# Square output projections and second FFN matmuls rewritten as seven-product block multiplication, with new placement of the residual, attention and FFN buffers

A Trainium2 kernel in Tile, reviewed for correctness before it was run.

## The reference

~~~python
import math
import jax, jax.numpy as jnp
from jax import lax
import numpy as np
D_MODEL = 1024
BATCH = 1
SEQ = 512
DEPTH = 2
N_MIXERS = 2
N_A_LAYERS = (DEPTH + 1) // 2
N_B_LAYERS = DEPTH // 2
DIL_CONFIGS = ((128, 1), (512, 4), (2048, 16))
N_GROUPS = len(DIL_CONFIGS)
A_HEADS = 8
A_HEAD_DIM = 128
A_WIDTH = A_HEADS * A_HEAD_DIM
A_QKV_COLS = 3 * N_GROUPS * A_WIDTH
B_HEADS = 8
Q_LORA = 256
KV_LORA = 128
NOPE_DIM = 128
ROPE_DIM = 64
V_DIM = 128
QK_DIM = NOPE_DIM + ROPE_DIM
B_IN_COLS = Q_LORA + KV_LORA + ROPE_DIM
D_FF = 4 * D_MODEL
ROPE_THETA = 10000.0
EPS = 1e-6
Q_BLOCK = 128
NEG_FILL = -1e30
kernel_name = "hybrid_dilated_mla_encoder"
def rms_norm(x, gain):
    xf = x.astype(jnp.float32)
    y = xf * lax.rsqrt(jnp.mean(xf * xf, axis=-1, keepdims=True) + EPS)
    return (y * gain.astype(jnp.float32)).astype(x.dtype)
def rope(x, seq_len):
    d = x.shape[-1]
    pos = jnp.arange(seq_len, dtype=jnp.float32)
    freqs = ROPE_THETA ** (-jnp.arange(0, d, 2, dtype=jnp.float32) / d)
    ang = pos[:, None] * freqs[None, :]
    cos = jnp.concatenate([jnp.cos(ang), jnp.cos(ang)], -1)[:, None, :]
    sin = jnp.concatenate([jnp.sin(ang), jnp.sin(ang)], -1)[:, None, :]
    xf = x.astype(jnp.float32)
    x1, x2 = xf[..., : d // 2], xf[..., d // 2:]
    rot = jnp.concatenate([-x2, x1], -1)
    return (xf * cos + rot * sin).astype(x.dtype)
def dilated_group(q, k, v, window, dilation):
    B, S, H, dh = q.shape
    half = window // (2 * dilation)
    span = dilation * half
    s_pad = -(-S // span) * span
    L = s_pad // dilation
    nb = L // half
    scale = 1.0 / math.sqrt(dh)
    def strided(t, extra):
        t = jnp.pad(t, ((0, 0), (0, s_pad - S), (0, 0), (0, 0))).reshape(B, L, dilation, H, dh)
        return jnp.pad(t, ((0, 0), (extra, extra), (0, 0), (0, 0), (0, 0)))
    qs = strided(q, 0).reshape(B, nb, half, dilation, H, dh).transpose(1, 0, 2, 3, 4, 5)
    ks = strided(k, half)
    vs = strided(v, half)
    qi = jnp.arange(half)[:, None]
    kj = jnp.arange(3 * half)[None, :]
    res = jnp.arange(dilation)[:, None, None]
    band = jnp.abs(qi + half - kj) <= half
    def block(args):
        n, qb = args
        kb = lax.dynamic_slice_in_dim(ks, n * half, 3 * half, axis=1)
        vb = lax.dynamic_slice_in_dim(vs, n * half, 3 * half, axis=1)
        m_k = (n - 1) * half + kj
        pos_k = m_k[None] * dilation + res
        valid = band[None] & (m_k[None] >= 0) & (pos_k < S)
        s = jnp.einsum('bqchd,bkchd->bchqk', qb, kb).astype(jnp.float32) * scale
        s = jnp.where(valid[None, :, None], s, NEG_FILL)
        mx = jnp.max(s, axis=-1, keepdims=True)
        p = jnp.exp(s - mx)
        den = jnp.sum(p, axis=-1)
        o = jnp.einsum('bchqk,bkchd->bqchd', p.astype(vb.dtype), vb).astype(jnp.float32)
        o = o / den.transpose(0, 3, 1, 2)[..., None]
        lse = (mx[..., 0] + jnp.log(den)).transpose(0, 3, 1, 2)
        return o, lse
    o, lse = lax.map(block, (jnp.arange(nb), qs))
    o = o.transpose(1, 0, 2, 3, 4, 5).reshape(B, s_pad, H, dh)[:, :S]
    lse = lse.transpose(1, 0, 2, 3, 4).reshape(B, s_pad, H)[:, :S]
    return o, lse
def dilated_mixer(h, w_qkv, q_gain, k_gain, w_o):
    B, S, _ = h.shape
    qkv = (h @ w_qkv).reshape(B, S, 3, N_GROUPS, A_HEADS, A_HEAD_DIM)
    outs, lses = [], []
    for g, (window, dil) in enumerate(DIL_CONFIGS):
        q = rope(rms_norm(qkv[:, :, 0, g], q_gain[g]), S)
        k = rope(rms_norm(qkv[:, :, 1, g], k_gain[g]), S)
        v = qkv[:, :, 2, g]
        o, lse = dilated_group(q, k, v, window, dil)
        outs.append(o)
        lses.append(lse)
    wts = jax.nn.softmax(jnp.stack(lses, 0), axis=0)
    o = wts[0][..., None] * outs[0]
    for g in range(1, N_GROUPS):
        o = o + wts[g][..., None] * outs[g]
    return o.reshape(B, S, A_WIDTH).astype(h.dtype) @ w_o
def mla_mixer(h, w_in, q_a_gain, w_qb, kv_a_gain, w_kvb, q_gain, k_gain, w_o):
    B, S, _ = h.shape
    lat = h @ w_in
    c_q = lat[..., :Q_LORA]
    c_kv = lat[..., Q_LORA:Q_LORA + KV_LORA]
    k_rope = lat[..., Q_LORA + KV_LORA:]
    q = (rms_norm(c_q, q_a_gain) @ w_qb).reshape(B, S, B_HEADS, QK_DIM)
    kv = (rms_norm(c_kv, kv_a_gain) @ w_kvb).reshape(B, S, B_HEADS, NOPE_DIM + V_DIM)
    k_nope, v = kv[..., :NOPE_DIM], kv[..., NOPE_DIM:]
    k = jnp.concatenate(
        [k_nope, jnp.broadcast_to(k_rope[:, :, None, :], (B, S, B_HEADS, ROPE_DIM))], -1)
    q = rms_norm(q, q_gain)
    k = rms_norm(k, k_gain)
    q = jnp.concatenate([q[..., :NOPE_DIM], rope(q[..., NOPE_DIM:], S)], -1)
    k = jnp.concatenate([k[..., :NOPE_DIM], rope(k[..., NOPE_DIM:], S)], -1)
    scale = 1.0 / math.sqrt(QK_DIM)
    nblk = S // Q_BLOCK
    qb = q.reshape(B, nblk, Q_BLOCK, B_HEADS, QK_DIM).transpose(1, 0, 2, 3, 4)
    def attend(qblk):
        s = jnp.einsum('bqhd,bkhd->bhqk', qblk, k).astype(jnp.float32) * scale
        p = jax.nn.softmax(s, axis=-1)
        return jnp.einsum('bhqk,bkhd->bqhd', p.astype(v.dtype), v)
    o = lax.map(attend, qb)
    o = o.transpose(1, 0, 2, 3, 4).reshape(B, S, B_HEADS * V_DIM)
    return o @ w_o
def sq_relu_mlp(h, w1, w2):
    a = jax.nn.relu(h @ w1)
    return (a * a) @ w2
def setup_inputs(seed: int = 0) -> dict:
    key = jax.random.key(seed)
    ks = jax.random.split(key, 16)
    def w(k, shape, fan_in):
        return jax.random.normal(k, shape, jnp.float32) * (fan_in ** -0.5)
    def gain(k, shape):
        return 1.0 + 0.05 * jax.random.normal(k, shape, jnp.float32)
    return {
        "x": jax.random.normal(ks[0], (BATCH, SEQ, D_MODEL), jnp.float32),
        "norm_mix": gain(ks[1], (DEPTH, D_MODEL)),
        "norm_ffn": gain(ks[2], (DEPTH, D_MODEL)),
        "a_w_qkv": w(ks[3], (N_A_LAYERS, D_MODEL, A_QKV_COLS), D_MODEL),
        "a_q_gain": gain(ks[4], (N_A_LAYERS, N_GROUPS, A_HEAD_DIM)),
        "a_k_gain": gain(ks[5], (N_A_LAYERS, N_GROUPS, A_HEAD_DIM)),
        "a_w_o": w(ks[6], (N_A_LAYERS, A_WIDTH, D_MODEL), A_WIDTH),
        "b_w_in": w(ks[7], (N_B_LAYERS, D_MODEL, B_IN_COLS), D_MODEL),
        "b_q_a_gain": gain(ks[8], (N_B_LAYERS, Q_LORA)),
        "b_w_qb": w(ks[9], (N_B_LAYERS, Q_LORA, B_HEADS * QK_DIM), Q_LORA),
        "b_kv_a_gain": gain(ks[10], (N_B_LAYERS, KV_LORA)),
        "b_w_kvb": w(ks[11], (N_B_LAYERS, KV_LORA, B_HEADS * (NOPE_DIM + V_DIM)), KV_LORA),
        "b_q_gain": gain(ks[12], (N_B_LAYERS, QK_DIM)),
        "b_k_gain": gain(ks[13], (N_B_LAYERS, QK_DIM)),
        "b_w_o": w(ks[14], (N_B_LAYERS, B_HEADS * V_DIM, D_MODEL), B_HEADS * V_DIM),
        "ffn_w1": w(jax.random.fold_in(ks[15], 0), (DEPTH, D_MODEL, D_FF), D_MODEL),
        "ffn_w2": w(jax.random.fold_in(ks[15], 1), (DEPTH, D_FF, D_MODEL), D_FF),
    }
def reference(x, norm_mix, norm_ffn, a_w_qkv, a_q_gain, a_k_gain, a_w_o,
              b_w_in, b_q_a_gain, b_w_qb, b_kv_a_gain, b_w_kvb, b_q_gain, b_k_gain, b_w_o,
              ffn_w1, ffn_w2):
    for i in range(DEPTH):
        h = rms_norm(x, norm_mix[i])
        j = i // N_MIXERS
        if i % N_MIXERS == 0:
            y = dilated_mixer(h, a_w_qkv[j], a_q_gain[j], a_k_gain[j], a_w_o[j])
        else:
            y = mla_mixer(h, b_w_in[j], b_q_a_gain[j], b_w_qb[j], b_kv_a_gain[j],
                          b_w_kvb[j], b_q_gain[j], b_k_gain[j], b_w_o[j])
        x = x + y
        h = rms_norm(x, norm_ffn[i])
        x = x + sq_relu_mlp(h, ffn_w1[i], ffn_w2[i])
    return x
_drawn_inputs = setup_inputs
def setup_inputs(seed=0):
    import zlib
    import numpy as np
    out = dict(_drawn_inputs(seed))
    spreads = {}
    factors = {'norm_mix': 3.711,
     'a_q_gain': 8.0,
     'a_k_gain': 8.0,
     'b_q_a_gain': 8.0,
     'b_kv_a_gain': 4.39,
     'b_q_gain': 8.0,
     'b_k_gain': 8.0}
    for name, (base, spread) in spreads.items():
        noise = np.random.default_rng([zlib.crc32(name.encode()), seed]).standard_normal(out[name].shape)
        drawn = base * np.exp(spread * noise) if base else spread * noise
        out[name] = __import__('jax').numpy.asarray(drawn.astype(out[name].dtype))
    for name, factor in factors.items():
        out[name] = (out[name] * factor).astype(out[name].dtype)
    return out
~~~

## The kernel before

This version passed the check below.

Parts that the change does not touch are left out, as marked.

~~~python
import math
from contextlib import ExitStack
import numpy as np
import concourse.bass as bass
import concourse.tile as tile
from concourse import mybir
from concourse._compat import with_exitstack
F32 = mybir.dt.float32
F32R = mybir.dt.float32r
AF = mybir.ActivationFunctionType
ALU = mybir.AluOpType
AX = mybir.AxisListType
PSUM = bass.MemoryType.PSUM
P = 128
S = 512
NT = S // P
D = 1024
KD = D // P
NG = 3
HA = 8
HB = 8
DH = 128
QL, KVL, RD = 256, 128, 64
QKD = DH + RD
DFF = 4096
EPS = 1e-6
THETA = 10000.0
NEG = -1e30
SCALE_A = 1.0 / math.sqrt(DH)
SCALE_B = 1.0 / math.sqrt(QKD)
SEG_A = [128, 64, 192, 0]
SEG_B = [448, 256, 384, 320]
C_ID = 0
C_COSB = C_ID + P
C_SINB = C_COSB + NT * 32
C_COSA = C_SINB + NT * 32
C_SINA = C_COSA + NT * 64
# ... lines 38 to 40 left out
C_SEL = C_M0 + NT * 256
# ... lines 42 to 44 left out
C_ALL = C_I4 + 4
C_KEEP = C_COSA
# ... lines 47 to 70 left out
def encoder_kernel(ctx: ExitStack, tc: tile.TileContext, x, norm_mix, norm_ffn, a_w_qkv, a_q_gain, a_k_gain,
# ... lines 72 to 74 left out
    V, A, G, PE = nc.vector, nc.scalar, nc.gpsimd, nc.tensor
# ... lines 76 to 81 left out
    cpool = ctx.enter_context(tc.tile_pool(name="cpool", bufs=1))
    big = ctx.enter_context(tc.tile_pool(name="big", bufs=1))
    wp = ctx.enter_context(tc.tile_pool(name="wp", bufs=4))
    gp = ctx.enter_context(tc.tile_pool(name="gp", bufs=1))
    st = ctx.enter_context(tc.tile_pool(name="st", bufs=6))
    acc_p = ctx.enter_context(tc.tile_pool(name="acc_p", bufs=4, space=PSUM))
    tp_p = ctx.enter_context(tc.tile_pool(name="tp_p", bufs=2, space=PSUM))
    sc_p = ctx.enter_context(tc.tile_pool(name="sc_p", bufs=2, space=PSUM))
    ck = cpool.tile([P, C_KEEP], F32, name="ck")
    ident = ck[:, C_ID:C_ID + P]
    nhalf = cpool.tile([P, 8], F32, name="nhalf")
    V.memset(nhalf, -0.5)
    warm = cpool.tile([P, 1], F32, name="warm")
# ... lines 95 to 97 left out
    def rstd_of(ss, n, dim, name):
        v = st.tile([P, 8], F32, tag="rs_v", name=nm("rs_v"))
        G.tensor_scalar(v[:, :n], ss, 1.0 / dim, EPS, op0=ALU.mult, op1=ALU.add)
        r = st.tile([P, 8], F32, tag=name, name=nm(name))
# ... lines 102 to 104 left out
    def load_raw(src, nk, dims, n):
        raw = wp.tile([P, 2, 512], F32, tag="raw", name=nm("raw"), bufs=3)
# ... lines 107 to 114 left out
    def load_unit(src, nk, dims, n, key=None):
        raw = early.pop(key) if key in early else load_raw(src, nk, dims, n)
        hi = wp.tile([P, 2, 512], F32R, tag="whi", name=nm("whi"))
        lo = wp.tile([P, 2, 512], F32R, tag="wlo", name=nm("wlo"))
# ... lines 119 to 121 left out
    def run_block(units, groups, n, mm, evac, outs=NT, name=None, halves=1):
        accs = [acc_p.tile([P, 512], F32, tag="acc", name=nm("acc")) for _ in range(outs)]
# ... lines 124 to 126 left out
        for gi, g in enumerate(groups):
# ... lines 128 to 145 left out
            kt0 = nkt
    def act_stationary(hT, n):
        def mm(r, kt, hi, lo, hv):
            ah = hT[:, kt, 0, r * P:(r + 1) * P]
            al = hT[:, kt, 1, r * P:(r + 1) * P]
            sl = slice(0, n)
            return [(ah, hi[:, :n], sl), (ah, lo[:, :n], sl), (al, hi[:, :n], sl)]
        return mm
    def w_units(w, n0, n):
        v = w.rearrange("(k p) c -> p k c", p=P)
        return [(v[:, k:k + 2, n0:n0 + n], 2, None) for k in range(0, v.shape[1], 2)]
    def norm_tile(r, src, gain_b, hT, pool, xn_bufs=2, xn_tag="xn"):
        ss = st.tile([P, 8], F32, tag="nss", name=nm("nss"))
        xn = pool.tile([P, D], F32, tag=xn_tag, name=nm("xn"), bufs=xn_bufs)
# ... lines 160 to 162 left out
        for half in range(2):
            tp = tp_p.tile([P, 512], F32, tag="tp", name=nm("tp"))
# ... lines 165 to 171 left out
    def gain_table(src, n, name):
        t = gp.tile([P, D], F32, tag="gain", name=nm(name))
        nc.sync.dma_start(t[:, :n], src.partition_broadcast(P))
        return t
    def new_hT():
        return big.tile([P, KD, 2, S], F32R, tag="hT", name=nm("hT"))
    hT = new_hT()
    x16 = ctx.enter_context(tc.tile_pool(name="x16", bufs=1))
# ... lines 180 to 183 left out
    oT = x16.tile([P, HA, S], F32, tag="x16", name="oT")
    with tc.tile_pool(name="apool", bufs=1, reuse_waits="tile") as ap_, \
            tc.tile_pool(name="aw", bufs=2, reuse_waits="tile") as aw, \
            tc.tile_pool(name="adram", bufs=2, space=bass.MemoryType.DRAM) as ad:
        xts = [aw.tile([P, D], F32, tag="vt", name=nm("xt")) for r in range(2)]
        xts += [ap_.tile([P, D], F32, tag=f"P0{r}", name=nm("xt")) for r in range(2)]
# ... lines 190 to 194 left out
        ca = ap_.tile([P, C_ALL - C_KEEP], F32, name="ca")
        gqk = ap_.tile([P, 2, NG * DH], F32, name="gqk")
# ... lines 197 to 218 left out
        nsinA = ap_.tile([P, NT, 64], F32, name="nsinA")
        V.tensor_scalar(nsinA, sinA, -1.0, None, op0=ALU.mult)
        cosg, sing = {}, {}
        def tables(g):
            eng = V if g == 0 else G
            cg = ap_.tile([P, NT, 2, DH], F32, name=f"cosg{g}")
            sg = ap_.tile([P, NT, 2, DH], F32, name=f"sing{g}")
# ... lines 226 to 231 left out
        def qk_block(b, g, Pt, stats, first):
            qkT = aw.tile([P, 4, S], F32, tag="qkT", name=nm("qkT"))
            def evac(r, acc):
                a4 = acc.rearrange("p (c d) -> p c d", c=4)
                a5 = acc.rearrange("p (t h d) -> p t h d", t=2, h=2)
                ss = st.tile([P, 8], F32, tag="qss", name=nm("qss"))
                junk = aw.tile([P, P], F32, tag="junk", name=nm("junk"), bufs=1)
                for c in range(4):
                    A.activation(junk, a4[:, c], AF.Square, accum_out=ss[:, c:c + 1])
                t1 = aw.tile([P, 4, DH], F32, tag="t1", name=nm("t1"))
                t2 = aw.tile([P, 4, DH], F32, tag="t2", name=nm("t2"))
# ... lines 243 to 253 left out
                tp = tp_p.tile([P, 512], F32, tag="tp", name=nm("tp"))
# ... lines 255 to 265 left out
            for h in range(2):
                qT, kT = qkT[:, h], qkT[:, 2 + h]
                for part in range(2 if g == 0 else 1):
                    sc = sc_p.tile([P, 512], F32, tag="sc", name=nm("sc"))
# ... lines 270 to 283 left out
                    else:
# ... lines 285 to 289 left out
                        mk = (m1 if g == 1 else m2).unsqueeze(1).broadcast_to([P, NT, P])
                        V.tensor_tensor(pv, sv, mk, op=ALU.add)
                        cols = range(NT)
                    c0, c1 = cols[0], cols[-1] + 1
                    V.tensor_reduce(m[:, g, h, c0:c1], pv, axis=AX.X, op=ALU.max)
                    V.tensor_scalar(nb[:, g, h, c0:c1], m[:, g, h, c0:c1], -SCALE_A, None, op0=ALU.mult)
                    for c in cols:
                        A.activation(pt[:, c], pt[:, c], AF.Exp, bias=nb[:, g, h, c:c + 1], scale=SCALE_A,
                                     accum_out=den[:, g, h, c:c + 1])
        def v_block(b, h, vd):
            vt = aw.tile([P, NT, NG, DH], F32, tag="vt", name=nm("vt"))
            def evac(r, acc):
                A.activation(vt[:, r], acc[:, :384].rearrange("p (g d) -> p g d", g=NG), AF.Copy)
            units = [(w7[:, k:k + 2, 2, :, 2 * b + h, :], 2, NG) for k in range(0, KD, 2)]
            run_block(units, [1] * 4, 384, act_stationary(hT, 384), evac)
            nc.sync.dma_start(vd.rearrange("(m r) d -> m r d", r=NT), vt[:, :, 0, :])
            return vt
        def merge(stats, Pt, both):
            m, den, _ = stats
            xsel = aw.tile([P, 16, 32], F32, tag="xsel", name=nm("xsel"), bufs=1)
            for s_, t in enumerate((m, den)):
                V.tensor_tensor(xsel[:, 8 * s_:8 * s_ + 8], t[:, 0].rearrange("p h i -> p (h i)").unsqueeze(2)
                                .broadcast_to([P, 8, 32]), sel.unsqueeze(1).broadcast_to([P, 8, 32]), op=ALU.mult)
            ps = sc_p.tile([P, 512], F32, tag="sc", name=nm("scm"))
            xs = xsel.rearrange("p (s i) j -> p s (i j)", s=4)
            for s_ in range(4):
                PE.matmul(ps[:, 4 * s_:4 * s_ + 4], lhsT=xs[:, s_], rhs=r4, start=True, stop=True)
            V.tensor_copy(m[:, 0], ps[:, 0:8].rearrange("p (h r) -> p h r", h=2))
            V.tensor_copy(den[:, 0], ps[:, 8:16].rearrange("p (h r) -> p h r", h=2))
            mx = st.tile([P, 2, NT], F32, tag="mx", name=nm("mx"), bufs=2)
            e = st.tile([P, NG, 2 * NT], F32, tag="me", name=nm("me"), bufs=2)
            w = st.tile([P, NG, 2 * NT], F32, tag="mw", name=nm("mw"), bufs=2)
# ... lines 322 to 324 left out
            V.tensor_tensor(e, mf, mx.rearrange("p h i -> p (h i)").unsqueeze(1).broadcast_to([P, NG, 8]),
                            op=ALU.subtract)
            A.activation(e, e, AF.Exp, scale=SCALE_A)
            V.tensor_tensor(w, e, den.rearrange("p g h i -> p g (h i)"), op=ALU.mult)
            V.tensor_tensor(w[:, 0], w[:, 0], w[:, 1], op=ALU.add)
            V.tensor_tensor(w[:, 0], w[:, 0], w[:, 2], op=ALU.add)
            V.reciprocal(w[:, 1], w[:, 0])
            V.tensor_tensor(e, e, w[:, 1].unsqueeze(1).broadcast_to([P, NG, 8]), op=ALU.mult)
# ... lines 333 to 338 left out
            ps2 = sc_p.tile([P, 512], F32, tag="sc", name=nm("scm"))
            for h in range(2):
                PE.matmul(ps2[:, 4 * h:4 * h + 4], lhsT=xs2[:, h], rhs=i4, start=True, stop=True)
            V.tensor_copy(e[:, 0], ps2[:, 0:8])
            ev = e.rearrange("p g (h i) -> p g h i", h=2)
# ... lines 344 to 347 left out
        def pv(b, h, Pt, vt, v0n, v0c):
            pts = []
            for g in (1, 2):
                tp = tp_p.tile([P, 512], F32, tag="tp", name=nm("tp"))
                for r in range(NT):
                    transpose(tp[:, r * P:(r + 1) * P], Pt[g][h][:, r])
                pT = aw.tile([P, 512], F32, tag="pT", name=nm("pT"), bufs=4)
                V.tensor_copy(pT, tp)
                pts.append(pT)
            for part in range(2):
                tp = tp_p.tile([P, 512], F32, tag="tp", name=nm("tp"))
                for i in range(NT):
                    transpose(tp[:, i * P:(i + 1) * P], Pt[0][h][:, i, part * P:(part + 1) * P])
                pT = aw.tile([P, 512], F32, tag="pT", name=nm("pT"), bufs=4)
                A.activation(pT.rearrange("p (i r j) -> p i r j", i=NT, r=NT),
                             tp.rearrange("p (i j r) -> p i r j", i=NT, r=NT), AF.Copy)
                pts.append(pT)
            o = sc_p.tile([P, 512], F32, tag="sc", name=nm("sco"))
            ov = o.rearrange("p (r m) -> p r m", r=NT)
            for r in range(NT):
                for g in (1, 2):
                    PE.matmul(o[:, r * P:(r + 1) * P], lhsT=vt[:, r, g], rhs=pts[g - 1][:, r * P:(r + 1) * P],
                              start=(r == 0 and g == 1), stop=False, skip_group_check=True)
            for i in range(NT):
                for part, vv in ((0, v0n), (1, v0c)):
                    PE.matmul(ov[:, :, 32 * i:32 * i + 32], lhsT=vv[:, i], rhs=pts[2 + part][:, i * P:(i + 1) * P],
                              start=False, stop=(i == NT - 1 and part == 1), skip_group_check=True)
            V.tensor_copy(oT[:, 2 * b + h], o)
        for b in range(HA // 2):
            Pt = [[ap_.tile([P, NT, 256 if g == 0 else P], F32, tag=f"P{g}{h}", name=nm("P")) for h in range(2)]
                  for g in range(NG)]
            stats = [st.tile([P, NG, 2, NT], F32, tag=f"stat{j}", name=nm("stat"), bufs=2) for j in range(3)]
            def qk_all():
                for g in range(NG):
                    if b == 0:
                        tables(g)
                    qk_block(b, g, Pt, stats, b == 0 and g == 0)
            def v_all(h):
                vd = ad.tile([S, DH], F32, tag="vd", name=nm("vd"), bufs=2)
                vt = v_block(b, h, vd)
                v0n = ap_.tile([P, NT, DH], F32, tag="v0n", name=nm("v0n"), bufs=2)
                v0c = ap_.tile([P, NT, DH], F32, tag="v0c", name=nm("v0c"), bufs=2)
                nc.sync.dma_start(v0n, vd.rearrange("(i p) d -> p i d", p=P))
                for i in range(NT):
                    for s_, off in ((0, SEG_A[i]), (1, SEG_B[i])):
                        nc.sync.dma_start(v0c[64 * s_:64 * s_ + 64, i], vd[off:off + 64, :])
                return vt, v0n, v0c
            last = b == HA // 2 - 1
            if last:
                vs = [v_all(0)]
                qk_all()
                merge(stats, Pt, True)
                vs.append(v_all(1))
                oA = new_hT()
            else:
                qk_all()
                vs = [v_all(0), v_all(1)]
                merge(stats, Pt, False)
            for h in range(2):
                pv(b, h, Pt, *vs[h])
    def project(oT_hl, w, resid, gain_src, hT_n, pool, g_name, base=None):
        gain = gain_table(gain_src, D, g_name)
        for c in range(2):
            def evac(r, acc, c=c):
                cs = slice(512 * c, 512 * c + 512)
                V.tensor_tensor(resid[:, r, cs], (resid[:, r] if base is None else base[r])[:, cs], acc, op=ALU.add)
                if c == 1:
                    norm_tile(r, resid[:, r], gain, hT_n, pool)
            run_block(w_units(w, 512 * c, 512), [1, 1, 1, 1] if c == 0 else [4], 512, act_stationary(oT_hl, 512), evac)
    def mlp(w1, w2, hT_m, resid, pool, done):
        for half in range(2):
            a2 = pool.tile([P, 16, 2, S], F32R, tag="a2", name=nm("a2"))
            for grp in range(4):
                c0 = (half * 4 + grp) * 512
                first = half == 0 and grp == 0
                def mm(o, kt, hi, lo, hv, n=256 if first else 512):
                    wh, wl = hi[:, o * P:(o + 1) * P], lo[:, o * P:(o + 1) * P]
                    sl = slice(hv * n, hv * n + n)
                    hh, hl = hT_m[:, kt, 0, sl], hT_m[:, kt, 1, sl]
                    return [(wh, hh, sl), (wh, hl, sl), (wl, hh, sl)]
                def evac(o, acc, grp=grp):
                    f = grp * 4 + o
                    rl = pool.tile([P, D], F32, tag="rl", name=nm("rl"), bufs=2)[:, 0:S]
                    A.activation(rl, acc, AF.Relu)
                    A.activation(a2[:, f, 0], rl, AF.Square)
                    V.tensor_tensor(rl, rl, rl, op=ALU.mult)
                    V.tensor_tensor(a2[:, f, 1], rl, a2[:, f, 0].bitcast(F32), op=ALU.subtract)
                run_block(w_units(w1, c0, 512), [4] if first else [1] * 4, 512, mm, evac, halves=2 if first else 1)
            for c in range(2):
                def evac(r, acc, c=c):
                    sl = resid[:, r, 512 * c:512 * c + 512]
                    V.tensor_tensor(sl, sl, acc, op=ALU.add)
                    if half == 1:
                        done(r, c)
                run_block(w_units(w2[2048 * half:2048 * half + 2048, :], 512 * c, 512),
                          [1] * 4 + [4] if half == 1 and c == 1 else [1] * 8, 512, act_stationary(a2, 512), evac)
    resid = None
    h1p = tc.tile_pool(name="h1p", bufs=1, reuse_waits="tile")
    h1 = h1p.__enter__()
    hT = h1.tile([P, KD, 2, S], F32R, name="hT_f0")
    with tc.tile_pool(name="mo", bufs=1, reuse_waits="tile") as mo:
        for h in range(HA):
            A.activation(oA[:, h, 0], oT[:, h], AF.Copy)
            V.tensor_tensor(oA[:, h, 1], oT[:, h], oA[:, h, 0].bitcast(F32), op=ALU.subtract)
        resid = x16.tile([P, NT, D], F32, tag="x16", name="resid")
        xs = [mo.tile([P, D], F32, name=f"xs{r}") for r in range(NT)]
        for r in range(NT):
            nc.sync.dma_start(xs[r], x_v[:, r, :])
        project(oA, a_w_o[0], resid, norm_ffn[0:1, :].rearrange("o d -> (o d)"), hT, mo, "g_ffn0", xs)
    with tc.tile_pool(name="mlp0", bufs=1, reuse_waits="tile") as mp:
        state = {}
        def done0(r, c):
            if c == 0:
                return
            if r == 0:
                state["g"] = gain_table(norm_mix[1:2, :].rearrange("o d -> (o d)"), D, "g_mix1")
                state["hT"] = new_hT()
            norm_tile(r, resid[:, r], state["g"], state["hT"], mp, xn_bufs=2, xn_tag="rl")
        mlp(ffn_w1[0], ffn_w2[0], hT, resid, mp, done0)
    h1p.__exit__(None, None, None)
    hT = state["hT"]
    if True:
        with tc.tile_pool(name="bpool", bufs=1, reuse_waits="tile") as bp, \
                tc.tile_pool(name="bw", bufs=2, reuse_waits="tile") as bw:
            cosB = ck[:, C_COSB:C_SINB].rearrange("p (r d) -> p r d", r=NT)
            sinB = ck[:, C_SINB:C_COSA].rearrange("p (r d) -> p r d", r=NT)
            gl = gp.tile([P, D], F32, tag="gain", name="gl")
            nc.sync.dma_start(gl[:, 0:QL], b_q_a_gain[0].partition_broadcast(P))
            nc.sync.dma_start(gl[:, QL:QL + KVL], b_kv_a_gain[0].partition_broadcast(P))
            gr = bp.tile([P, 2, RD], F32, name="gr")
            gn = bp.tile([P, 2], F32, name="gn")
            for t, src in enumerate((b_q_gain, b_k_gain)):
                nc.sync.dma_start(gr[:, t], src[0, DH:QKD].partition_broadcast(P))
                nc.sync.dma_start(gn[:, t:t + 1], src[0, 0:DH].unsqueeze(1))
            cgB = bp.tile([P, NT, 2, RD], F32, name="cgB")
            sgB = bp.tile([P, NT, 2, RD], F32, name="sgB")
            for t in range(2):
                for hf in range(2):
                    gb = gr[:, t, hf * 32:hf * 32 + 32].unsqueeze(1).broadcast_to([P, NT, 32])
                    G.tensor_tensor(cgB[:, :, t, hf * 32:hf * 32 + 32], cosB, gb, op=ALU.mult)
                    G.tensor_tensor(sgB[:, :, t, hf * 32:hf * 32 + 32], sinB, gb, op=ALU.mult)
            G.tensor_scalar(sgB[:, :, :, 32:64], sgB[:, :, :, 32:64], -1.0, None, op0=ALU.mult)
            cT = bp.tile([P, 3, 2, S], F32R, name="cT")
            krr = bp.tile([P, NT, RD], F32, name="krr")
            ssr = bp.tile([P, NT], F32, name="ssr")
            def evac_lat(r, acc):
                junk = bw.tile([P, QL], F32, tag="junkb", name=nm("junkb"), bufs=1)
                ss = st.tile([P, 8], F32, tag="lss", name=nm("lss"))
                A.activation(junk, acc[:, 0:QL], AF.Square, accum_out=ss[:, 0:1])
                A.activation(junk[:, 0:KVL], acc[:, QL:QL + KVL], AF.Square, accum_out=ss[:, 1:2])
                A.activation(junk[:, 0:RD], acc[:, 384:448], AF.Square, accum_out=ssr[:, r:r + 1])
                v = st.tile([P, 8], F32, tag="rs_v", name=nm("rs_v"))
                G.tensor_scalar(v[:, 0:1], ss[:, 0:1], 1.0 / QL, EPS, op0=ALU.mult, op1=ALU.add)
                G.tensor_scalar(v[:, 1:2], ss[:, 1:2], 1.0 / KVL, EPS, op0=ALU.mult, op1=ALU.add)
                rs = st.tile([P, 8], F32, tag="lrs", name=nm("lrs"))
                G.tensor_tensor(rs[:, 0:2], v[:, 0:2], nhalf[:, 0:2], op=ALU.pow)
                cn = bw.tile([P, QL + KVL], F32, tag="cn", name=nm("cn"))
                V.scalar_tensor_tensor(cn[:, 0:QL], acc[:, 0:QL], rs[:, 0:1], gl[:, 0:QL], op0=ALU.mult, op1=ALU.mult)
                V.scalar_tensor_tensor(cn[:, QL:384], acc[:, QL:384], rs[:, 1:2], gl[:, QL:384], op0=ALU.mult,
                                       op1=ALU.mult)
                t2 = bw.tile([P, RD], F32, tag="kr2", name=nm("kr2"), bufs=1)
                V.tensor_tensor(krr[:, r], acc[:, 384:448], cgB[:, r, 1], op=ALU.mult)
                V.tensor_tensor(t2[:, 0:32], acc[:, 416:448], sgB[:, r, 1, 32:64], op=ALU.mult)
                V.tensor_tensor(t2[:, 32:64], acc[:, 384:416], sgB[:, r, 1, 0:32], op=ALU.mult)
                G.tensor_tensor(krr[:, r], krr[:, r], t2, op=ALU.add)
                tp = tp_p.tile([P, 512], F32, tag="tp", name=nm("tp"))
                for j in range(3):
                    transpose(tp[:, j * P:(j + 1) * P], cn[:, j * P:(j + 1) * P])
                tv = tp[:, :384].rearrange("p (k t) -> p k t", k=3)
                hi, lo = cT[:, :, 0, r * P:(r + 1) * P], cT[:, :, 1, r * P:(r + 1) * P]
                A.activation(hi, tv, AF.Copy)
                V.tensor_tensor(lo, tv, hi.bitcast(F32), op=ALU.subtract)
            wq = b_w_qb[0].rearrange("(k p) c -> p k c", p=P)
            wkv = b_w_kvb[0].rearrange("(k p) c -> p k c", p=P)
            def new_pair(p):
                d = {"p": p}
                d["qn"], d["qr"] = [None] * NT, [None] * NT
                d["kn"] = bw.tile([P, 2, 2, S], F32R, tag="kn", name=nm("kn"), bufs=2)
                d["kr"] = bw.tile([P, 2, 2, S], F32R, tag="kr", name=nm("kr"), bufs=2)
                d["v"] = bw.tile([P, NT, 2, DH], F32, tag="vb", name=nm("vb"), bufs=2)
                d["rq"] = bw.tile([P, NT, 2], F32, tag="rqs", name=nm("rqs"), bufs=2)
                d["wq"] = load_unit(wq[:, :, 384 * p:384 * p + 384], 2, None, 384)
                d["wkv"] = load_unit(wkv[:, :, 512 * p:512 * p + 512], 1, None, 512)
                return d
            def bank(d, which):
                pool, tag = {"s": (sc_p, "sc"), "p": (tp_p, "tp"), "o": (tp_p, "tp")}[which] \
                    if d["p"] == HB // 2 - 1 else (acc_p, "acc")
                return pool.tile([P, 512], F32, tag=tag, name=nm(tag))
            def proj(d, which, r, k0, n):
                hi, lo, nk = d[which]
                acc = sc_p.tile([P, 512], F32, tag="sc", name=nm("sc"))
                sl = slice(r * P, (r + 1) * P)
                for j in range(nk):
                    for i, (c, w) in enumerate(((0, hi), (0, lo), (1, hi))):
                        PE.matmul(acc[:, :n], lhsT=cT[:, k0 + j, c, sl], rhs=w[:, j, :n], start=(j == 0 and i == 0),
                                  stop=(j == nk - 1 and i == 2))
                return acc
            def q_chunk(d, r):
                acc = proj(d, "wq", r, 0, 384)
                a3 = acc[:, :384].rearrange("p (h d) -> p h d", h=2)
                junk = bw.tile([P, QL], F32, tag="junkb", name=nm("junkb"), bufs=1)
                ss = st.tile([P, 8], F32, tag="qss", name=nm("qss"))
                for h in range(2):
                    A.activation(junk[:, 0:QKD], a3[:, h], AF.Square, accum_out=ss[:, h:h + 1])
                rs = rstd_of(ss[:, 0:2], 2, QKD, "qrs")
                G.tensor_scalar(d["rq"][:, r], rs, SCALE_B, None, op0=ALU.mult)
                qs = bw.tile([P, 2, DH], F32, tag="qs", name=nm("qs"), bufs=2)
                A.activation(qs, a3[:, :, 0:DH], AF.Copy)
                rt = bw.tile([P, 2, RD], F32, tag="rt", name=nm("rt"), bufs=1)
                r2 = bw.tile([P, 2, RD], F32, tag="r2", name=nm("r2"), bufs=1)
                V.tensor_tensor(rt, a3[:, :, DH:QKD], cgB[:, r, 0].unsqueeze(1).broadcast_to([P, 2, RD]), op=ALU.mult)
                for hf in range(2):
                    o_ = 32 - 32 * hf
                    V.tensor_tensor(r2[:, :, hf * 32:hf * 32 + 32], a3[:, :, DH + o_:DH + o_ + 32],
                                    sgB[:, r, 0, o_:o_ + 32].unsqueeze(1).broadcast_to([P, 2, 32]), op=ALU.mult)
                rd = bw.tile([P, 2, 2, RD], F32, tag="rd", name=nm("rd"), bufs=2)
                G.tensor_tensor(rd, rt.unsqueeze(2).broadcast_to([P, 2, 2, RD]),
                                r2.unsqueeze(2).broadcast_to([P, 2, 2, RD]), op=ALU.add)
                def part2():
                    tp = tp_p.tile([P, 512], F32, tag="tp", name=nm("tp"))
                    for h in range(2):
                        transpose(tp[:, h * P:(h + 1) * P], qs[:, h])
                        transpose(tp[:, (2 + h) * P:(3 + h) * P], rd[:, h].rearrange("p c d -> p (c d)"))
                    tv = tp.rearrange("p (c t) -> p c t", c=4)
                    qn = bw.tile([P, 2, 2, P], F32R, tag=f"qn{r}", name=nm("qn"), bufs=1)
                    qr = bw.tile([P, 2, P], F32R, tag=f"qr{r}", name=nm("qr"), bufs=1)
                    d["qn"][r], d["qr"][r] = qn, qr
                    A.activation(qn[:, :, 0], tv[:, 0:2], AF.Copy, scale=gn[:, 0:1])
                    V.scalar_tensor_tensor(qn[:, :, 1], tv[:, 0:2], gn[:, 0:1], qn[:, :, 0].bitcast(F32),
                                           op0=ALU.mult, op1=ALU.subtract)
                    A.activation(qr, tv[:, 2:4], AF.Copy)
                    V.tensor_tensor(qr[64:128], tv[64:128, 2:4], qr[64:128].bitcast(F32), op=ALU.subtract)
                return part2
            def kv_chunk(d, r):
                acc = proj(d, "wkv", r, 2, 512)
                a4 = acc.rearrange("p (h c d) -> p h c d", h=2, c=2)
                junk = bw.tile([P, QL], F32, tag="junkb", name=nm("junkb"), bufs=1)
                ss = st.tile([P, 8], F32, tag="kss", name=nm("kss"))
                for h in range(2):
                    A.activation(junk[:, 0:DH], a4[:, h, 0], AF.Square, accum_out=ss[:, h:h + 1])
                G.tensor_tensor(ss[:, 0:2], ss[:, 0:2], ssr[:, r:r + 1].broadcast_to([P, 2]), op=ALU.add)
                rs = rstd_of(ss[:, 0:2], 2, QKD, "krs")
                A.activation(d["v"][:, r], a4[:, :, 1], AF.Copy)
                ks = bw.tile([P, 2, DH], F32, tag="ks", name=nm("ks"), bufs=2)
                V.tensor_tensor(ks, a4[:, :, 0], rs.unsqueeze(2).broadcast_to([P, 2, DH]), op=ALU.mult)
                kd = bw.tile([P, 2, 2, RD], F32, tag="kd", name=nm("kd"), bufs=2)
                G.tensor_tensor(kd, krr[:, r].unsqueeze(1).unsqueeze(1).broadcast_to([P, 2, 2, RD]),
                                rs.unsqueeze(2).unsqueeze(3).broadcast_to([P, 2, 2, RD]), op=ALU.mult)
                def part2():
                    tp = tp_p.tile([P, 512], F32, tag="tp", name=nm("tp"))
                    for h in range(2):
                        transpose(tp[:, h * P:(h + 1) * P], ks[:, h])
                        transpose(tp[:, (2 + h) * P:(3 + h) * P], kd[:, h].rearrange("p c d -> p (c d)"))
                    tv = tp.rearrange("p (c t) -> p c t", c=4)
                    sl = slice(r * P, (r + 1) * P)
                    kn, kr = d["kn"], d["kr"]
                    A.activation(kn[:, :, 0, sl], tv[:, 0:2], AF.Copy, scale=gn[:, 1:2])
                    V.scalar_tensor_tensor(kn[:, :, 1, sl], tv[:, 0:2], gn[:, 1:2], kn[:, :, 0, sl].bitcast(F32),
                                           op0=ALU.mult, op1=ALU.subtract)
                    A.activation(kr[:, :, 0, sl], tv[:, 2:4], AF.Copy)
                    V.tensor_tensor(kr[:, :, 1, sl], tv[:, 2:4], kr[:, :, 0, sl].bitcast(F32), op=ALU.subtract)
                return part2
            def score(d, h, r):
                qn, qr, kn, kr = d["qn"][r], d["qr"][r], d["kn"], d["kr"]
                rq = d["rq"][:, r, h:h + 1]
                sc = bank(d, "s")
                ops = [(qn[:, h, 0], kn[:, h, 0]), (qn[:, h, 0], kn[:, h, 1]), (qn[:, h, 1], kn[:, h, 0]),
                       (qr[:, h], kr[:, h, 0]), (qr[:, h], kr[:, h, 1])]
                for i, (lt, rt) in enumerate(ops):
                    PE.matmul(sc, lhsT=lt, rhs=rt, start=(i == 0), stop=(i == 4))
                mx = st.tile([P, 4], F32, tag="bmx", name=nm("bmx"))
                V.tensor_reduce(mx[:, 0:1], sc, axis=AX.X, op=ALU.max)
                V.tensor_scalar(mx[:, 1:2], mx[:, 0:1], rq, -1.0, op0=ALU.mult, op1=ALU.mult)
                pe = bw.tile([P, S], F32, tag="pe", name=nm("pe"), bufs=3)
                A.activation(pe, sc, AF.Exp, bias=mx[:, 1:2], scale=rq, accum_out=mx[:, 2:3])
                V.reciprocal(mx[:, 3:4], mx[:, 2:3])
                V.tensor_scalar(pe, pe, mx[:, 3:4], None, op0=ALU.mult)
                def part2(pT):
                    tp = bank(d, "p")
                    for j in range(NT):
                        transpose(tp[:, j * P:(j + 1) * P], pe[:, j * P:(j + 1) * P])
                    tv = tp.rearrange("p (j t) -> p j t", j=NT)
                    dst = pT[:, :, r * P:(r + 1) * P]
                    if r % 2:
                        A.activation(dst, tv, AF.Copy)
                    else:
                        V.tensor_copy(dst, tv)
                return part2
            def pv_b(d, h, pT):
                o = bank(d, "o")
                for j in range(NT):
                    PE.matmul(o, lhsT=d["v"][:, j, h], rhs=pT[:, j], start=(j == 0), stop=(j == NT - 1))
                hh = 2 * d["p"] + h
                A.activation(oB[:, hh, 0], o, AF.Copy)
                V.tensor_tensor(oB[:, hh, 1], o, oB[:, hh, 0].bitcast(F32), op=ALU.subtract)
            run_block(w_units(b_w_in[0], 0, 448), [2, 2], 448, act_stationary(hT, 448), evac_lat)
            oB = new_hT()
            cur = new_pair(0)
            late = []
            for r in range(NT):
                late.append(kv_chunk(cur, r))
                if r == 2:
                    late.append(q_chunk(cur, 0))
                if r:
                    late.pop(0)()
            for f in late:
                f()
            lag = 3
            pend, tail, nxt, pT = [], [], None, None
            plan = {2: [(kv_chunk, 0)], 3: [(kv_chunk, 1), (kv_chunk, 2)], 4: [(kv_chunk, 3), (q_chunk, 0)],
                    5: [(q_chunk, 1)], 6: [(q_chunk, 2)], 7: [(q_chunk, 3)]}
            for s_ in range(HB * NT + lag):
                p, c = divmod(s_, 8)
                if s_ < HB * NT:
                    if c == 0 and p:
                        cur = nxt
                    pend.append((cur, c // 4, c % 4, score(cur, c // 4, c % 4)))
                if s_ >= lag:
                    d, h2, r2, f = pend.pop(0)
                    if r2 == 0:
                        pT = bw.tile([P, NT, S], F32, tag="pT", name=nm("pT"))
                    f(pT)
                    if r2 == NT - 1:
                        pv_b(d, h2, pT)
                if p + 1 < HB // 2:
                    if c == 2:
                        nxt = new_pair(p + 1)
                    if s_ < NT - 1:
                        tail = tail + [q_chunk(cur, s_ + 1)]
                    fresh = [fn(nxt, r) for fn, r in plan.get(c, [])]
                    if c == 7:
                        tail, fresh = tail + fresh, []
                    for f in tail:
                        f()
                    tail = fresh
    bh = ctx.enter_context(tc.tile_pool(name="bh", bufs=1, reuse_waits="tile"))
    hT = bh.tile([P, KD, 2, S], F32R, name="hT_f1")
    if True:
        with tc.tile_pool(name="bn", bufs=1, reuse_waits="tile") as bn:
            project(oB, b_w_o[0], resid, norm_ffn[1:2, :].rearrange("o d -> (o d)"), hT, bn, "g_ffn1")
    with tc.tile_pool(name="mlp1", bufs=1, reuse_waits="tile") as mp:
        mlp(ffn_w1[1], ffn_w2[1], hT, resid, mp, lambda r, c: nc.sync.dma_start(
            out_v[:, r, 512 * c:512 * c + 512], resid[:, r, 512 * c:512 * c + 512]))
_INS = ['x', 'norm_mix', 'norm_ffn', 'a_w_qkv', 'a_q_gain', 'a_k_gain', 'a_w_o', 'b_w_in', 'b_q_a_gain', 'b_w_qb',
        'b_kv_a_gain', 'b_w_kvb', 'b_q_gain', 'b_k_gain', 'b_w_o', 'ffn_w1', 'ffn_w2']
_OUTS = [((1, 512, 1024), 'float32')]
def kernel(**inputs):
    import numpy as _np
    import concourse.bacc as _bacc
    import concourse.tile as _tile
    from concourse import mybir as _mybir
    from concourse.bass_utils import run_bass_kernel_spmd as _run
    nc = _bacc.Bacc("TRN2", target_bir_lowering=False, num_devices=1)
    arrays, args = {}, []
    for name in _INS:
        a = _np.ascontiguousarray(inputs[name])
        arrays[f"in_{name}_dram"] = a
        args.append(nc.dram_tensor(f"in_{name}_dram", a.shape, _mybir.dt.from_np(a.dtype), kind="ExternalInput").ap())
    c = shape_constants()
    arrays["in_consts_dram"] = c
    args.append(nc.dram_tensor("in_consts_dram", c.shape, _mybir.dt.from_np(c.dtype), kind="ExternalInput").ap())
    for i, (shape, dtype) in enumerate(_OUTS):
        dt = _mybir.dt.from_np(_np.dtype(dtype))
        args.append(nc.dram_tensor(f"out_{i}_dram", shape, dt, kind="ExternalOutput").ap())
    with _tile.TileContext(nc, schedule_with_timeline_sim=True) as tc:
        encoder_kernel(tc, *args)
    r = _run(nc, [arrays], core_ids=[0])
    got = tuple(r.results[0][f"out_{i}_dram"] for i in range(len(_OUTS)))
    return got[0]
~~~

## The change

The two output projections and every 1024-row slice of `w2` are 512×1024 by 1024×1024 products. The new `wino` splits each into 2×2 blocks and computes it with seven block products instead of eight, in the Winograd form of Strassen's scheme. Operand sums are formed in fp32 on the vector engine and then split into hi/lo fp32r as before. Partial sums stay in PSUM chains that are added into `resid` at the points where they are needed. The FFN now runs in four chunks of 1024 hidden features, so its activations can sit unsplit in two 16 KiB buffers, and `oT`, `oB`, `pTs` and `resid` are placed to fit around them.

~~~diff
--- before.py
+++ after.py
@@ -397,75 +397,160 @@
                 vs = [v_all(0)]
                 qk_all()
                 merge(stats, Pt, True)
                 vs.append(v_all(1))
-                oA = new_hT()
             else:
                 qk_all()
                 vs = [v_all(0), v_all(1)]
                 merge(stats, Pt, False)
             for h in range(2):
                 pv(b, h, Pt, *vs[h])
-    def project(oT_hl, w, resid, gain_src, hT_n, pool, g_name, base=None):
-        gain = gain_table(gain_src, D, g_name)
-        for c in range(2):
-            def evac(r, acc, c=c):
-                cs = slice(512 * c, 512 * c + 512)
-                V.tensor_tensor(resid[:, r, cs], (resid[:, r] if base is None else base[r])[:, cs], acc, op=ALU.add)
-                if c == 1:
-                    norm_tile(r, resid[:, r], gain, hT_n, pool)
-            run_block(w_units(w, 512 * c, 512), [1, 1, 1, 1] if c == 0 else [4], 512, act_stationary(oT_hl, 512), evac)
-    def mlp(w1, w2, hT_m, resid, pool, done):
-        for half in range(2):
-            a2 = pool.tile([P, 16, 2, S], F32R, tag="a2", name=nm("a2"))
-            for grp in range(4):
-                c0 = (half * 4 + grp) * 512
-                first = half == 0 and grp == 0
+    def wino(tag, Aq, w, pool, resid, order, done=None):
+        v = w.rearrange("(k p) c -> p k c", p=P)
+        raw, S = {}, {}
+        def load(key, slot):
+            ki, ni = key
+            raw[key] = []
+            for u in range(2):
+                t = pool.tile([P, 2, 512], F32, tag=f"wq{slot}", name=nm("wq"), bufs=2)
+                k0 = 4 * ki + 2 * u
+                nc.sync.dma_start(t, v[:, k0:k0 + 2, 512 * ni:512 * ni + 512])
+                raw[key].append(t)
+        for key, slot in zip(((0, 0), (0, 1), (1, 1), (1, 0)), SLOTS[tag % 2]):
+            load(key, slot)
+        b11, b12, b22, b21 = raw[0, 0], raw[0, 1], raw[1, 1], raw[1, 0]
+        def sub(o, x, y):
+            for u in range(2):
+                V.tensor_tensor(o[u], x[u], y[u], op=ALU.subtract)
+        def stmp(name, x, y, op):
+            if name not in S:
+                S[name] = pool.tile([P, 4, 256], F32, tag="S", name=nm("S"), bufs=2)
+            V.tensor_tensor(S[name], x, y, op=op)
+        def split_a(x):
+            t = pool.tile([P, 4, 2, 256], F32R, tag="asp", name=nm("asp"), bufs=3)
+            A.activation(t[:, :, 0], x, AF.Copy)
+            V.tensor_tensor(t[:, :, 1], x, t[:, :, 0].bitcast(F32), op=ALU.subtract)
+            return t
+        def split_w(x):
+            hi = wp.tile([P, 2, 512], F32R, tag="whi", name=nm("whi"))
+            lo = wp.tile([P, 2, 512], F32R, tag="wlo", name=nm("wlo"))
+            A.activation(hi, x, AF.Copy)
+            V.tensor_tensor(lo, x, hi.bitcast(F32), op=ALU.subtract)
+            return hi, lo
+        def need_t1():
+            if "t1" not in raw:
+                sub(b11, b12, b11)
+                raw["t1"] = b11
+        def operands(p):
+            if p == 1:
+                return Aq(0, 0), b11
+            if p == 5:
+                stmp("c", Aq(1, 0), Aq(1, 1), ALU.add)
+                need_t1()
+                return S["c"], b11
+            if p == 6:
+                stmp("c", S["c"], Aq(0, 0), ALU.subtract)
+                sub(b11, b22, b11)
+                return S["c"], b11
+            if p == 3:
+                stmp("c", Aq(0, 1), S["c"], ALU.subtract)
+                return S["c"], b22
+            if p == 7:
+                stmp("d", Aq(0, 0), Aq(1, 0), ALU.subtract)
+                need_t1()
+                sub(b12, b22, b12)
+                return S["d"], b12
+            if p == 2:
+                return Aq(0, 1), b21
+            sub(b11, b21, b11)
+            return Aq(1, 1), b11
+        def add_to(i, n, banks):
+            for t in range(2):
+                sl = resid[:, 2 * i + t, 512 * n:512 * n + 512]
+                V.tensor_tensor(sl, sl, banks[t], op=ALU.add)
+        banks = {}
+        for step, (p, chain, first, last, adds) in enumerate(order):
+            a, wq = operands(p)
+            at = split_a(a)
+            if first:
+                pl, tg = {"a": (sc_p, "sc"), "b": (tp_p, "tp"), "d": (acc_p, "acc") if order is ORDER_P else (tp_p, "tp")}[chain]
+                banks[chain] = [pl.tile([P, 512], F32, tag=tg, name=nm(tg)) for _ in range(2)]
+            bk = banks[chain]
+            for u in range(2):
+                hi, lo = split_w(wq[u])
+                for t in range(2):
+                    for j in range(2):
+                        k = 2 * u + j
+                        ah = at[:, k, 0, t * P:(t + 1) * P]
+                        al = at[:, k, 1, t * P:(t + 1) * P]
+                        for i, (lt, rt) in enumerate(((ah, hi), (ah, lo), (al, hi))):
+                            PE.matmul(bk[t], lhsT=lt, rhs=rt[:, j], start=(first and k == 0 and i == 0),
+                                      stop=(k == 3 and i == 2), skip_group_check=True)
+            for i, n in adds:
+                add_to(i, n, bk)
+            if done is not None:
+                done(step)
+    SLOTS = ((0, 1, 2, 3), (2, 1, 3, 0))
+    ORDER = [(1, "a", True, False, [(0, 0)]), (5, "b", True, False, [(1, 1)]), (6, "a", False, False, [(0, 1)]),
+             (3, "b", False, True, [(0, 1)]), (7, "a", False, False, [(1, 1)]), (2, "d", True, True, [(0, 0)]),
+             (4, "a", False, True, [(1, 0)])]
+    ORDER_P = [(1, "a", True, False, [(0, 0)]), (7, "d", True, True, [(1, 0), (1, 1)]),
+               (5, "b", True, False, [(1, 1)]), (6, "a", False, False, [(0, 1), (1, 1)]),
+               (3, "b", False, True, [(0, 1)]), (2, "d", True, True, [(0, 0)]), (4, "a", False, True, [(1, 0)])]
+    def mlp(layer, w1, w2, hT_m, resid, pool, done):
+        a2s = {}
+        def up(ch):
+            if ch % 2:
+                a2 = pool.tile([P, 8, S], F32, tag="a2", name=nm("a2"))
+            else:
+                a2 = x16.tile([P, 8, S], F32, tag="x16", name=nm("a2"))
+            a2s[ch] = a2
+            for grp in range(2):
+                c0 = ch * 1024 + grp * 512
+                first = c0 == 0
                 def mm(o, kt, hi, lo, hv, n=256 if first else 512):
                     wh, wl = hi[:, o * P:(o + 1) * P], lo[:, o * P:(o + 1) * P]
                     sl = slice(hv * n, hv * n + n)
                     hh, hl = hT_m[:, kt, 0, sl], hT_m[:, kt, 1, sl]
                     return [(wh, hh, sl), (wh, hl, sl), (wl, hh, sl)]
                 def evac(o, acc, grp=grp):
                     f = grp * 4 + o
-                    rl = pool.tile([P, D], F32, tag="rl", name=nm("rl"), bufs=2)[:, 0:S]
-                    A.activation(rl, acc, AF.Relu)
-                    A.activation(a2[:, f, 0], rl, AF.Square)
-                    V.tensor_tensor(rl, rl, rl, op=ALU.mult)
-                    V.tensor_tensor(a2[:, f, 1], rl, a2[:, f, 0].bitcast(F32), op=ALU.subtract)
+                    A.activation(a2[:, f], acc, AF.Relu)
+                    A.activation(a2[:, f], a2[:, f], AF.Square)
                 run_block(w_units(w1, c0, 512), [4] if first else [1] * 4, 512, mm, evac, halves=2 if first else 1)
-            for c in range(2):
-                def evac(r, acc, c=c):
-                    sl = resid[:, r, 512 * c:512 * c + 512]
-                    V.tensor_tensor(sl, sl, acc, op=ALU.add)
-                    if half == 1:
-                        done(r, c)
-                run_block(w_units(w2[2048 * half:2048 * half + 2048, :], 512 * c, 512),
-                          [1] * 4 + [4] if half == 1 and c == 1 else [1] * 8, 512, act_stationary(a2, 512), evac)
-    resid = None
-    h1p = tc.tile_pool(name="h1p", bufs=1, reuse_waits="tile")
-    h1 = h1p.__enter__()
-    hT = h1.tile([P, KD, 2, S], F32R, name="hT_f0")
-    with tc.tile_pool(name="mo", bufs=1, reuse_waits="tile") as mo:
-        for h in range(HA):
-            A.activation(oA[:, h, 0], oT[:, h], AF.Copy)
-            V.tensor_tensor(oA[:, h, 1], oT[:, h], oA[:, h, 0].bitcast(F32), op=ALU.subtract)
-        resid = x16.tile([P, NT, D], F32, tag="x16", name="resid")
-        xs = [mo.tile([P, D], F32, name=f"xs{r}") for r in range(NT)]
-        for r in range(NT):
-            nc.sync.dma_start(xs[r], x_v[:, r, :])
-        project(oA, a_w_o[0], resid, norm_ffn[0:1, :].rearrange("o d -> (o d)"), hT, mo, "g_ffn0", xs)
+        def down(ch):
+            a2 = a2s.pop(ch)
+            wino(layer * 4 + ch, lambda i, j: a2[:, 4 * j:4 * j + 4, 256 * i:256 * i + 256],
+                 w2[1024 * ch:1024 * ch + 1024, :], pool, resid, ORDER, done if ch == 3 else None)
+        up(0)
+        for ch in range(1, 4):
+            up(ch)
+            down(ch - 1)
+        down(3)
+    def project(tag, oS, w, resid, gain_src, pool, g_name):
+        gain = gain_table(gain_src, D, g_name)
+        hT_n = new_hT()
+        def done(step):
+            for r in {5: (0, 1), 6: (2, 3)}.get(step, ()):
+                norm_tile(r, resid[:, r], gain, hT_n, pool, xn_tag="S")
+        wino(tag, lambda i, j: oS[:, 4 * j:4 * j + 4, 256 * i:256 * i + 256], w, pool, resid, ORDER_P, done)
+        return hT_n
+    res_p = ctx.enter_context(tc.tile_pool(name="res_p", bufs=1, reuse_waits="tile"))
+    resid = res_p.tile([P, NT, D], F32, name="resid")
+    for r in range(NT):
+        nc.sync.dma_start(resid[:, r], x_v[:, r, :])
     with tc.tile_pool(name="mlp0", bufs=1, reuse_waits="tile") as mp:
+        hT = project(1, oT, a_w_o[0], resid, norm_ffn[0:1, :].rearrange("o d -> (o d)"), mp, "g_ffn0")
         state = {}
-        def done0(r, c):
-            if c == 0:
+        def done0(step):
+            if step < len(ORDER) - 2:
                 return
-            if r == 0:
+            if step == len(ORDER) - 2:
                 state["g"] = gain_table(norm_mix[1:2, :].rearrange("o d -> (o d)"), D, "g_mix1")
                 state["hT"] = new_hT()
-            norm_tile(r, resid[:, r], state["g"], state["hT"], mp, xn_bufs=2, xn_tag="rl")
-        mlp(ffn_w1[0], ffn_w2[0], hT, resid, mp, done0)
-    h1p.__exit__(None, None, None)
+            for r in ((0, 1) if step == len(ORDER) - 2 else (2, 3)):
+                norm_tile(r, resid[:, r], state["g"], state["hT"], mp, xn_tag="S")
+        mlp(0, ffn_w1[0], ffn_w2[0], hT, resid, mp, done0)
     hT = state["hT"]
     if True:
         with tc.tile_pool(name="bpool", bufs=1, reuse_waits="tile") as bp, \
                 tc.tile_pool(name="bw", bufs=2, reuse_waits="tile") as bw:
@@ -637,12 +722,12 @@
                 o = bank(d, "o")
                 for j in range(NT):
                     PE.matmul(o, lhsT=d["v"][:, j, h], rhs=pT[:, j], start=(j == 0), stop=(j == NT - 1))
                 hh = 2 * d["p"] + h
-                A.activation(oB[:, hh, 0], o, AF.Copy)
-                V.tensor_tensor(oB[:, hh, 1], o, oB[:, hh, 0].bitcast(F32), op=ALU.subtract)
+                A.activation(oB[:, hh], o, AF.Copy)
             run_block(w_units(b_w_in[0], 0, 448), [2, 2], 448, act_stationary(hT, 448), evac_lat)
-            oB = new_hT()
+            oB = x16.tile([P, HB, S], F32, tag="x16", name="oB")
+            pTs = big.tile([P, 2, NT, S], F32, tag="hT", name="pTs")
             cur = new_pair(0)
             late = []
             for r in range(NT):
                 late.append(kv_chunk(cur, r))
@@ -664,9 +749,9 @@
                     pend.append((cur, c // 4, c % 4, score(cur, c // 4, c % 4)))
                 if s_ >= lag:
                     d, h2, r2, f = pend.pop(0)
                     if r2 == 0:
-                        pT = bw.tile([P, NT, S], F32, tag="pT", name=nm("pT"))
+                        pT = pTs[:, h2]
                     f(pT)
                     if r2 == NT - 1:
                         pv_b(d, h2, pT)
                 if p + 1 < HB // 2:
@@ -679,16 +764,17 @@
                         tail, fresh = tail + fresh, []
                     for f in tail:
                         f()
                     tail = fresh
-    bh = ctx.enter_context(tc.tile_pool(name="bh", bufs=1, reuse_waits="tile"))
-    hT = bh.tile([P, KD, 2, S], F32R, name="hT_f1")
-    if True:
-        with tc.tile_pool(name="bn", bufs=1, reuse_waits="tile") as bn:
-            project(oB, b_w_o[0], resid, norm_ffn[1:2, :].rearrange("o d -> (o d)"), hT, bn, "g_ffn1")
     with tc.tile_pool(name="mlp1", bufs=1, reuse_waits="tile") as mp:
-        mlp(ffn_w1[1], ffn_w2[1], hT, resid, mp, lambda r, c: nc.sync.dma_start(
-            out_v[:, r, 512 * c:512 * c + 512], resid[:, r, 512 * c:512 * c + 512]))
+        hT = project(0, oB, b_w_o[0], resid, norm_ffn[1:2, :].rearrange("o d -> (o d)"), mp, "g_ffn1")
+        def store(r, c):
+            nc.sync.dma_start(out_v[:, r, 512 * c:512 * c + 512], resid[:, r, 512 * c:512 * c + 512])
+        def done1(step):
+            for i, n in {3: [(0, 1)], 4: [(1, 1)], 5: [(0, 0)], 6: [(1, 0)]}.get(step, []):
+                for t in range(2):
+                    store(2 * i + t, n)
+        mlp(1, ffn_w1[1], ffn_w2[1], hT, resid, mp, done1)
 _INS = ['x', 'norm_mix', 'norm_ffn', 'a_w_qkv', 'a_q_gain', 'a_k_gain', 'a_w_o', 'b_w_in', 'b_q_a_gain', 'b_w_qb',
         'b_kv_a_gain', 'b_w_kvb', 'b_q_gain', 'b_k_gain', 'b_w_o', 'ffn_w1', 'ffn_w2']
 _OUTS = [((1, 512, 1024), 'float32')]
 def kernel(**inputs):
~~~

## The check

The check is the build for the chip, then a run in the instruction-level simulator with its race detector on. The run must end, and the outputs must be finite and agree with the reference within bounds. The ways it can end:

A. it passes
B. a data race: two accesses to the same memory (SBUF, PSUM or DRAM) that nothing orders, a PSUM bank conflict among them
C. a semaphore race: a wait that different increments can meet, or an increment or clear that is not ordered with a wait and can change what the wait sees
D. deadlock or hang: instructions wait on each other for ever, whether the build finds the cycle, the simulator stops, or the run times out
E. NaN or inf turns up in an output or on the way
F. wrong values: finite, but they differ from the reference by more than the check allows
G. a read of memory that was never written or still holds another tile's data, or an access out of bounds
H. the build refuses the kernel: no space, an operand or instruction that the hardware rules do not allow, or a check of the builder such as low-precision accumulation
I. the chip stops the program with an error

## The review, before the run

**Algebra.** This was the first suspect. The `operands` function yields S1=A21+A22, S2=S1−A11, S4=A12−S2, S3=A11−A21, T1=B12−B11, T2=B22−T1, T3=B22−B12 and B21−T2.
- In `ORDER`, chain a holds M1, then M1+M6, then +M7, then +M4. Chain b holds M5, then M5+M3.
- The adds give C00=M1+M2, C01=(M1+M6)+(M5+M3), C11=M5+(M1+M6+M7) and C10=M1+M6+M7+M4. Expanding each returns the plain block product. The sign of M4 is right because `sub(b11, b21, b11)` forms B21−T2.
- In `ORDER_P`, M7 goes separately to (1,0) and (1,1), and chain a omits it. The sums match.
- `need_t1` runs once in either order, before b12 is overwritten by T3.

**Indices.** `Aq(i,j)` takes k-tiles 4j..4j+3 and columns 256i..256i+255. Sub-tile `t` therefore maps to `resid[:, 2*i + t]`. Weight unit `u`, slice `j` is k=2u+j on both operands. The local dict `S` shadows the global only inside `wino`, which does not use the integer there.

**PSUM.** Eight banks: acc 4, tp 2, sc 2.
- Chain a owns both sc banks throughout. Chain b owns both tp banks and ends before d takes them in `ORDER`; d uses acc in `ORDER_P`.
- `start` is set only at `first and k == 0 and i == 0`, so each bank's written-bits are cleared once. Later products continue with start=False and add, as the Trainium skill's PSUM page describes; a `stop` clears nothing there. `skip_group_check=True` permits the reopened group.
- `add_to` reads the same tiles, so the next product waits for the read through Tile's tracking.
- `norm_tile` takes tp banks only after b or d is consumed.

**Slots, in code order.**
- `wq0..3`: two tiles per load, bufs=2. All uses of the previous `wino` precede the next load, whichever `SLOTS` row applies.
- `S`: c and d fill two slots, and `xn` arrives after both are last read (steps 5 and 6).
- `asp`: bufs=3, one per product. `whi`/`wlo`: four each, two per product; the `[4]` group still finds four.
- `x16`: oT, a2 of chunks 0 and 2, oB, then chunks 0 and 2 again. `up(2)` comes after `down(0)`, and `up(3)` after `down(1)` for the pool's a2.
- `hT`: phase A, ffn0, mix1, pTs, ffn1. Each tile's last reader is emitted before the next tile's first write; `new_hT()` in `project` is early, but its first write is not.
- `gain`: one slot, strictly sequential.

**Space per partition.** An MLP phase formerly held 32 (h1 or bh) + 64 (a2) + 8 (rl) = 104 KiB above the common pools. It now holds resid 16 + wq 32 + S 8 + asp 24 + a2 16 = 96 KiB. Phase B adds 16 KiB for resid and drops the two 8 KiB `pT` buffers, so it is unchanged. Phase A is unchanged.

**Completion points.** Rows 0–1 are complete at step 5 and rows 2–3 at step 6 in both orders, which matches `done` and `done0`. `done1` stores (0,1), (1,1), (0,0) and (1,0) after steps 3, 4, 5 and 6, each after its last add, and only for chunk 3. All of `out` is covered.

**Uninitialised or stale reads.** `resid` is fully loaded by four DMAs. `pTs[:, h2]` gets all four row tiles before `pv_b`, and the two halves do not overlap. `a2[:, f]` is squared in place after Relu on one engine, with tracked dependencies.

**Numerics, the place that deserves the least trust.** Operand sums such as S2 and T2 grow by about √3 each and then cancel, so error rises by a small factor over the direct product. The three-term fp32r split limits it to about 1e-6 relative. Layer 1 has q/k gains near 8, giving scores with a spread near 64, so about 1e-4 in the probabilities is plausible. That should stay inside a sensible bound, but the bound is not shown.

Chances: A 82%, B 2%, C 1%, D 4%, E 1%, F 5%, G 2%, H 3%, I 0%.

Forecast: A.

## The result

The version passed the check. It also gave the right result on a Trainium2 chip.

## Which parts matter

Each of these was run through the same check:

- the change without its part at lines 683 to 690 (from `bh = ctx.enter_context(tc.tile_pool(name="bh", bufs=1, reuse_waits="ti`) of the kernel before: was refused by the build ("AssertionError: in_.size() = 134217728, out.size() = 131072 in_.shape = (128, 128, 8, 2, 512), out.shape = (128, 1024) /   line 798, in kernel: encoder_kernel(tc, *args) /   line 772, in encoder_kernel: project(oB, b_w_o[0], resid, norm_ffn[1:2, :].rearrange("o d -> (o d)"), hT, bn, "g_ffn1")")

## Why

The algebra carries the most risk, because a wrong sign or an early overwrite gives finite wrong numbers. The weight blocks are overwritten in place, so order is everything. In `ORDER`, product 1 reads b11 as B11. `need_t1` then turns it into T1 = B12−B11, `sub(b11, b22, b11)` into T2 = B22−T1, and `sub(b11, b21, b11)` into B21−T2. That last sign is why product 4 can be added on chain a like the rest.

`ORDER_P` runs product 7 second, and that product overwrites b12 with T3. Its branch calls `need_t1()` before `sub(b12, b22, b12)`, so T1 is taken from the original B12. With those two lines swapped, product 5 and everything built on T1 would use T3−B11. No check on shapes or races would see it (not run).

Each bank tile of a chain is started once, by the first matmul into it: `start=(first and k == 0 and i == 0)`. Later products of the chain add to what is there. With `start` true for each product, step 2 of `ORDER` would overwrite M1 with M6 (not run). The vector engine reads the bank between products in `add_to`. The Trainium skill's page on PSUM allows a synchronised read in the middle of a group. The tile framework supplies the synchronisation, since reader and next writer name the same tile.

The banks fit because chain a keeps both `sc` banks from step 0 to step 6, and nothing else in `wino` uses that pool. Had chain d used `sc` in `ORDER`, product 2's new tiles at step 5 would come before product 4 at step 6 in code order. They would wait for banks whose last use comes after them in the code, so the build could deadlock unless product 4 were scheduled ahead of them (not run). In fact d takes `tp` after chain b's last add at step 3 of `ORDER`, and `acc` in `ORDER_P`.

The activation buffers rely on a lookahead of at most one. Even chunks take the single `x16` slot and odd chunks the pool's single `a2` slot. The loop emits `up(ch)` and then `down(ch - 1)`, so `up(2)` follows `down(0)` and `up(3)` follows `down(1)`. Emitting one more `up` ahead would put the waiting writer before the readers that free its slot (not run). The `hT` slot follows the same rule: `state["hT"]` is first written at step 5 of `down(3)`, after all four `up` calls have read the old tile.

The completion hooks match the sums. In both orders columns 0 and 1 of block row 0 have their last add by step 5, and block row 1 by step 6. That is when `norm_tile` reads rows 0–1 and 2–3. `done1` stores each block after its last add: (0,1), (1,1), (0,0), (1,0) after steps 3 to 6.

The one run with a part left out concerns the interface. The old call passes seven positional arguments and the new `project` also takes seven, so Python accepts it. `hT` then lands in `gain_src`. Broadcasting it gives (128, 128, 8, 2, 512), or 134217728 elements, against a gain slice of (128, 1024), or 131072, and the build stops. That shows the second call of `project` had to change with its definition; it says nothing about algebra, banks or slots.

The evidence does not give the numerical margin. The pass shows that the error was inside the bound, not by how much.

## On a chip

A simulator pass does not by itself show that the matrix unit's rounding of the split operands, or the reopened PSUM groups, behave alike on silicon; the Trainium skill's PSUM page warns that wrongly cleared written-bits give wrong numbers and no error. Here the chip run also gave the right result, so neither spoiled this case, though no error size was shown.

## The review in hindsight

The forecast was right. The step that decided it was expanding both product orders against the in-place updates, down to "The sign of M4 is right because `sub(b11, b21, b11)` forms B21−T2", followed by assigning every chain its banks by step.

The numerics paragraph rests on an assumption it does not state. It says "Operand sums such as S2 and T2 grow by about √3 each", which assumes independent entries with zero mean. The FFN operand comes from Relu followed by Square, so it is never negative, and S1 = A21+A22 adds means rather than only spreads. S4 and B21−T2 also have four terms each, so S2 and T2 are not the sums with the most terms. The figure "about 1e-6 relative" was not derived from anything shown.

The forecast stood because the bound was wide enough, which the review admitted it could not see. It also did not mention that the old second call passes as many positional arguments as the new `project` takes, which makes a stale call there fail late and obscurely.

## What to carry to other kernels

When a block product is replaced by a seven-product scheme with in-place operand updates, write out the contents of each buffer after every step and expand each output block for every order used. Then list, per step, which accumulation chain holds which banks, and check that the first matmul into each bank of a chain, and no later one, sets `start`. When a helper's parameters change meaning but not number, check every call site: a stale call is accepted by Python and here surfaced only as a size mismatch in a DMA.
